# A change to a kernel

A Trainium2 kernel in Tile. Each change is traced through the code before it is run; then its result is given, and at the end why.

## The inputs

From the reference program:

~~~python
D_MODEL = 1024
BATCH = 1
SEQ = 512
DEPTH = 2
N_MIXERS = 2
HEAD_DIM = 128
N_MAIN_HEADS = 12
N_MEM_HEADS = 4
N_MEM = 256
INNER = (N_MAIN_HEADS + N_MEM_HEADS) * HEAD_DIM
MAIN_W = N_MAIN_HEADS * HEAD_DIM
MEM_W = N_MEM_HEADS * HEAD_DIM
RET_KEY_DIM = HEAD_DIM // 2
BLOCK_Q = 128
RET_CHUNK = 128
ROPE_BASE = 10000.0
EPS = 1e-6
NEG = -1e30
FOX_IN = 3 * MAIN_W + N_MAIN_HEADS + MEM_W + INNER
RET_IN = 2 * N_MAIN_HEADS * RET_KEY_DIM + MAIN_W + MEM_W + INNER
N_FOX = len(range(0, DEPTH, N_MIXERS))
N_RET = len(range(1, DEPTH, N_MIXERS))
kernel_name = "fox_retention_interleaved_hybrid"
_drawn_inputs = setup_inputs
def setup_inputs(seed: int = 0) -> dict:
    key = jax.random.key(seed)
    ks = jax.random.split(key, 10)
    f32 = jnp.float32
    x = jax.random.normal(ks[0], (BATCH, SEQ, D_MODEL), f32)
    mem = jax.random.normal(ks[1], (BATCH, N_MEM, D_MODEL), f32)
    norm_g = 1.0 + 0.02 * jax.random.normal(ks[2], (DEPTH, D_MODEL), f32)
    fox_w_in = jax.random.normal(ks[3], (N_FOX, D_MODEL, FOX_IN), f32) * D_MODEL ** -0.5
    fox_b_f = 3.0 + 0.5 * jax.random.normal(ks[4], (N_FOX, N_MAIN_HEADS), f32)
    ret_w_in = jax.random.normal(ks[5], (N_RET, D_MODEL, RET_IN), f32) * D_MODEL ** -0.5
    mem_norm_g = 1.0 + 0.02 * jax.random.normal(ks[6], (D_MODEL,), f32)
    w_mem_kv = jax.random.normal(ks[7], (DEPTH, D_MODEL, 2 * MEM_W), f32) * D_MODEL ** -0.5
    w_out = jax.random.normal(ks[8], (DEPTH, INNER, D_MODEL), f32) * INNER ** -0.5
    final_norm_g = 1.0 + 0.02 * jax.random.normal(ks[9], (D_MODEL,), f32)
    return {"x": x, "mem": mem, "norm_g": norm_g, "fox_w_in": fox_w_in, "fox_b_f": fox_b_f,
            "ret_w_in": ret_w_in, "mem_norm_g": mem_norm_g, "w_mem_kv": w_mem_kv,
            "w_out": w_out, "final_norm_g": final_norm_g}
def setup_inputs(seed=0):
    import zlib
    import numpy as np
    out = dict(_drawn_inputs(seed))
    spreads = {}
    factors = {'norm_g': 2.703, 'mem_norm_g': 8.0, 'final_norm_g': 2.846}
    for name, (base, spread) in spreads.items():
        noise = np.random.default_rng([zlib.crc32(name.encode()), seed]).standard_normal(out[name].shape)
        drawn = base * np.exp(spread * noise) if base else spread * noise
        out[name] = __import__('jax').numpy.asarray(drawn.astype(out[name].dtype))
    for name, factor in factors.items():
        out[name] = (out[name] * factor).astype(out[name].dtype)
    return out
~~~

## The kernel

This version passes the check below. Parts that the changes do not touch are left out, as marked.

~~~python
from contextlib import ExitStack, contextmanager
import math
import concourse.bass as bass
import concourse.tile as tile
from concourse import mybir
from concourse._compat import with_exitstack
F32 = mybir.dt.float32
F32R = mybir.dt.float32r
I32 = mybir.dt.int32
AF = mybir.ActivationFunctionType
ALU = mybir.AluOpType
PSUM = bass.MemoryType.PSUM
DRAM = bass.MemoryType.DRAM
D = 1024
S = 512
NMEM = 256
EPS = 1e-6
NEG_SCALE = -1.0 / math.sqrt(128.0)
BIG = 1e30
BUFS = dict(raw=4, w=4, qk=10, sqs=2, vv=7, gg=8, sz=2, pT=1, dd=5, p=2, cbc=2, km=6, acc=3, s=2, at=3)
TAGS = dict(acc="acc", s="s", t="at", o="at")
MANUAL = ("PE",)
TLS = False
PRIO = (-1, 0, -1, 4)
PBASE = 1000
SPAN5 = 17
SPAN5F = 16
XSQ = 4.3
H0 = 2.6
WARM = 13
MAXK = 1.4
WT = 1088
@with_exitstack
def tile_hybrid(ctx, tc, x_in, xT_in, mem_in, memT_in, g_cols, norm_g, fin_g, b_f, wv0, wp, index, consts, cosT, sinT, dec, out):
    nc = tc.nc
    P = 128
    KD = D // P
    NT = S // P
    cst = ctx.enter_context(tc.tile_pool(name="cst", bufs=1))
    xp = ctx.enter_context(tc.tile_pool(name="xp", bufs=1))
    wpool = ctx.enter_context(tc.tile_pool(name="wpool", bufs=BUFS["w"]))
    work = ctx.enter_context(tc.tile_pool(name="work", bufs=2))
    small = ctx.enter_context(tc.tile_pool(name="small", bufs=4))
    dram = ctx.enter_context(tc.tile_pool(name="dram", bufs=1, space=DRAM))
    psum = ctx.enter_context(tc.tile_pool(name="psum", bufs=1, space=PSUM))
    def ps_at(kind, shape, dt, name):
        tag = TAGS[kind]
        return psum.tile(shape, dt, name=name, tag=tag, bufs=BUFS[tag])
    V, A, G, PE = nc.vector, nc.scalar, nc.gpsimd, nc.tensor
    def mm_group(ps, terms):
        n = len(terms)
        for i, (l, r) in enumerate(terms):
            PE.matmul(ps, lhsT=l, rhs=r, start=(i == 0), stop=(i == n - 1))
    def split3(lh, ll, rh, rl):
        return [(lh, rh), (lh, rl), (ll, rh)]
# ... lines 56 to 58 left out
    def due(chunk):
        saved = tc.cur_priority
        tc.cur_priority = PBASE + int(chunk * 100)
        yield
        tc.cur_priority = saved
    def tile_(tag, shape, dt=F32):
        return work.tile(shape, dt, name=tag, bufs=BUFS[tag])
    csb = cst.tile([P, P], F32, name="csb")
    gc = cst.tile([P, 2 * KD], F32, name="gc")
    rbm = cst.tile([P, NMEM], F32, name="rbm")
    ident = csb[:, 0:P]
    ones = cst.tile([P, P], F32R, name="ones")
    nhalf = cst.tile([P, 1], F32, name="nhalf")
    G.memset(nhalf, -0.5)
    eps_t = cst.tile([P, 1], F32, name="eps_t")
    G.memset(eps_t, EPS)
    xt = [xp.tile([P, D], F32, name=f"x{t}") for t in range(NT)]
    hH = xp.tile([P, KD, S], F32R, name="hH")
    hL = xp.tile([P, KD, S], F32R, name="hL")
    km_d = [dram.tile([P, 2, NMEM], F32, name=f"kmd{h}") for h in range(4)]
    vm_d = [dram.tile([P, 2, 512], F32, name=f"vmd{i}") for i in range(2)]
    c_d = dram.tile([12, S], F32, name="c_d")
    st = {}
    def load(ap, tag="vv"):
        t = tile_(tag, [P, D])
        nc.sync.dma_start(out=t, in_=ap)
        return t
    def load_g(ap):
        return load(ap.partition_broadcast(P))
    order = []
    raws, pieces = {}, {}
    nload, nprep = [0], [0]
    def is_v0(key):
        return key[:3] == (0, "v", 0)
    def load_piece():
        i = nload[0]
        if i < len(order):
            key = order[i]
            raw = wpool.tile([P, WT], F32, name="raw", bufs=BUFS["raw"])
            if is_v0(key):
                nc.sync.dma_start(out=raw[:, :1072], in_=wv0[index[key]])
            else:
                nc.sync.dma_start(out=raw[:, :1024], in_=wp[index[key]])
            raws[key] = raw
            nload[0] += 1
    def prep_piece(between=()):
        i = nprep[0]
        if i < len(order):
            key = order[i]
            n = 1072 if is_v0(key) else 1024
            raw = raws.pop(key)
            H = wpool.tile([P, WT], F32R, name="wH", bufs=BUFS["w"])
            L = wpool.tile([P, WT], F32R, name="wL", bufs=BUFS["w"])
            if i == 0:
                V.tensor_copy(out=H[:, :512], in_=raw[:, :512])
                A.copy(out=H[:, 512:n], in_=raw[:, 512:n])
                for f in between:
                    f()
            else:
                A.copy(out=H[:, :n], in_=raw[:, :n])
            V.tensor_tensor(out=L[:, :n], in0=raw[:, :n], in1=H[:, :n].bitcast(F32), op=ALU.subtract)
            pieces[key] = (H, L)
            nprep[0] += 1
            load_piece()
    def retire(*keys):
        for k in keys:
            pieces.pop(k)
            with due(first_use.get(order[min(nprep[0], len(order) - 1)], 0) + PRIO[2]):
                prep_piece()
    retired = []
    def flush_retired():
        retire(*retired)
        retired.clear()
    def split_to(dH, dL, src, scale=None):
        if scale is None:
            A.copy(out=dH, in_=src)
            V.tensor_tensor(out=dL, in0=src, in1=dH.bitcast(F32), op=ALU.subtract)
        else:
            A.activation(dH, src, AF.Copy, scale=scale)
            V.scalar_tensor_tensor(out=dL, in0=src, scalar=scale, in1=dH.bitcast(F32), op0=ALU.mult, op1=ALU.subtract)
    def split_new(tag, src, scale=None):
        H, L = tile_(tag, [P, 512], F32R), tile_(tag, [P, 512], F32R)
        split_to(H, L, src, scale)
        return H, L
    def acc_tile():
        return ps_at("acc", [P, 512], F32, name="acc")
    def rstd_of(src, junk, name):
        ss = small.tile([P, 1], F32, name="ss")
        r = small.tile([P, 1], F32, name="rstd")
        r2 = small.tile([P, 1], F32, name=name, bufs=1)
        A.activation(junk, src, AF.Square, accum_out=ss)
        G.tensor_scalar(out=r, in0=ss, scalar1=1.0 / D, scalar2=EPS, op0=ALU.mult, op1=ALU.add)
        G.tensor_tensor(out=r2, in0=r, in1=nhalf, op=ALU.pow)
        return r2
    def spread(rs, dst):
        pb = ps_at("t", [P, 4, P], F32, name="pt")
        for i, r in enumerate(rs):
            PE.matmul(pb[:, i, :], lhsT=r.to_broadcast([P, P]), rhs=ident, start=True, stop=True)
        n = len(rs)
        A.copy(out=dst[:, :n * P], in_=pb[:, :n, :].rearrange("p n c -> p (n c)"))
    def normed(src, g, dst):
        ss = small.tile([P, 1], F32, name="ss")
        r = small.tile([P, 1], F32, name="rstd")
        r2 = small.tile([P, 1], F32, name="rstd2")
        junk = tile_("vv", [P, D]) if dst is src else dst
        A.activation(junk, src, AF.Square, accum_out=ss)
        G.tensor_scalar(out=r, in0=ss, scalar1=1.0 / D, scalar2=EPS, op0=ALU.mult, op1=ALU.add)
        G.tensor_tensor(out=r2, in0=r, in1=nhalf, op=ALU.pow)
        V.scalar_tensor_tensor(out=dst, in0=src, scalar=r2, in1=g, op0=ALU.mult, op1=ALU.mult)
    def transposes(xn, dests):
        for hf in range(2):
            pt = ps_at("t", [P, 4, P], F32, name="pt")
            for k in range(4):
                c = (hf * 4 + k) * P
                PE.transpose(pt[:, k, :], xn[:, c:c + P], ident)
            for dH, dL, ks in dests(hf):
                split_to(dH, dL, pt[:, ks, :])
    def norm_gen(t, g_key):
        xn = tile_("vv", [P, D])
        normed(xt[t], st[g_key], xn)
        yield
        transposes(xn, lambda hf: [(hH[:, hf * 4:hf * 4 + 4, t * P:(t + 1) * P],
                                    hL[:, hf * 4:hf * 4 + 4, t * P:(t + 1) * P], slice(0, 4))])
        yield
    def f_T(key, done):
        box = {}
        def part(i):
            H, L = pieces[key]
            if i == 0:
                box["ps"] = acc_tile()
            n = 0
            for a, b in ((H, hH), (H, hL), (L, hH)):
                for k in range(KD):
                    if n // 12 == i:
                        PE.matmul(box["ps"], lhsT=a[:, k * P:(k + 1) * P], rhs=b[:, k, :], start=(n == 0), stop=(n == 23))
                    n += 1
            if i == 1:
                done(box["ps"])
                retire(key)
        return [([key], lambda: part(0)), ([], lambda: part(1))]
    def f_q(l, kind, h, scale):
        def done(ps):
            st[l, kind, h] = split_new("qk", ps, scale)
        return f_T((l, kind, h), done)
    def f_z(l, h):
        def done(ps):
            sz = tile_("sz", [P, 512])
            A.activation(sz, ps, AF.Tanh, scale=0.5)
            V.scalar_tensor_tensor(out=sz, in0=sz, scalar=1.0, in1=ps, op0=ALU.add, op1=ALU.mult)
            st[l, "z", h] = sz
        return f_T((l, "z", h), done)
    def f_rot(l, kind, pr):
        def done(ps):
            r, sw = tile_("dd", [P, 512]), tile_("dd", [P, 512])
# ... lines 213 to 216 left out
            with due(now[0] + PRIO[3]):
# ... lines 218 to 220 left out
                for u in range(2):
                    a, b = slice(u * 64, u * 64 + 64), slice(64 - u * 64, 128 - u * 64)
                    H = tile_("qk", [P, 512], F32R)
# ... lines 224 to 227 left out
                    else:
                        L = tile_("qk", [P, 512], F32R)
# ... lines 230 to 234 left out
    def f_v(l, pr):
        keys = [(l, "v", pr, i) for i in range(2)]
        first = l == 0 and pr == 0
        n = 268 if first else 256
        per = 1 if first else 2
        box = {}
        def part(t):
            if t == 0:
                st[l, "v", pr] = [tile_("vv", [P, 4, 256], F32R) for _ in range(2)]
                if first:
                    st["fl"] = small.tile([P, NT, 12], F32, name="fl", bufs=1)
            vH, vL = st[l, "v", pr]
            if t % per == 0:
                box["ps"] = acc_tile()
            ps, u = box["ps"], t % per
            terms = []
            for i, key in enumerate(keys):
                H, L = pieces[key]
                for k4 in range(4):
                    k = i * 4 + k4
                    terms += split3(hH[:, k, t * P:(t + 1) * P], hL[:, k, t * P:(t + 1) * P],
                                    H[:, k4 * n:(k4 + 1) * n], L[:, k4 * n:(k4 + 1) * n])
            mm_group(ps[:, u * 256:u * 256 + n], terms)
            if u == per - 1:
                src = ps[:, :per * 256].rearrange("p (u c) -> p u c", u=per)
                split_to(vH[:, t + 1 - per:t + 1, :], vL[:, t + 1 - per:t + 1, :], src)
                if first:
                    V.tensor_tensor(out=st["fl"][:, t, :], in0=ps[:, 256:268], in1=bfb, op=ALU.add)
            if t == NT - 1:
                retire(*keys)
        return [(keys if t == 0 else [], lambda t=t: part(t)) for t in range(NT)]
    def f_v2(l, prs):
        keys = [(l, "v2", prs[0], i) for i in range(4)]
        box = {}
        def part(t, hf):
            if (t, hf) == (0, 0):
                for pr in prs:
                    st[l, "v", pr] = [tile_("vv", [P, 4, 256], F32R) for _ in range(2)]
            if hf == 0:
                box["ps"] = acc_tile()
            ps = box["ps"]
            ts = slice(t * P, (t + 1) * P)
            for i in (2 * hf, 2 * hf + 1):
                H, L = pieces[keys[i]]
                for k2 in range(2):
                    k, c = 2 * i + k2, slice(k2 * 512, (k2 + 1) * 512)
                    for n, (a, b) in enumerate(split3(hH[:, k, ts], hL[:, k, ts], H[:, c], L[:, c])):
                        PE.matmul(ps, lhsT=a, rhs=b, start=(k == 0 and n == 0), stop=(k == KD - 1 and n == 2))
                if t == NT - 1:
                    retire(keys[i])
            if hf:
                for u, pr in enumerate(prs):
                    vH, vL = st[l, "v", pr]
                    split_to(vH[:, t, :], vL[:, t, :], ps[:, u * 256:(u + 1) * 256])
        return [(keys[2 * hf:2 * hf + 2] if t == 0 else [], lambda t=t, hf=hf: part(t, hf)) for t in range(NT) for hf in range(2)]
    def out_terms(l, pc, heads, t, c0=0, c1=512):
        H, L = pc
        terms = []
        for k2, h in enumerate(heads):
            gH, gL = st[l, "g", h]
            c = slice(k2 * 512 + c0, k2 * 512 + c1)
            terms += split3(gH[:, t * P:(t + 1) * P], gL[:, t * P:(t + 1) * P], H[:, c], L[:, c])
        return terms
    def add_x(ps, t, c0, c1):
        dst = xt[t][:, c0:c1]
        V.tensor_tensor(out=dst, in0=ps, in1=dst, op=ALU.add)
    def out_block(l, pcs, heads, t, hf):
        ps = acc_tile()
        mm_group(ps, sum([out_terms(l, pc, heads[2 * i:2 * i + 2], t) for i, pc in enumerate(pcs)], []))
        add_x(ps, t, hf * 512, hf * 512 + 512)
    def f_out(l, pairs):
        heads = [h for pr in pairs for h in (pr * 2, pr * 2 + 1)]
        res = []
        for hf in range(2):
            keys = [(l, "o", pr, hf) for pr in pairs]
            step = 3 - len(pairs)
            for t in range(0, NT, step):
                def fn(t=t, hf=hf, keys=keys):
                    for t2 in range(t, t + step):
                        out_block(l, [pieces[k] for k in keys], heads, t2, hf)
                    if t + step == NT:
                        retire(*keys)
                res.append((keys if t == 0 else [], fn))
        return res
    def f_out_last(l, prs, after, fine=False):
        keys = [(l, "o", pr, hf) for hf in range(2) for pr in prs]
        blocks = [(t, c, c + 512) for t in range(NT) for c in (0, 512)]
# ... lines 322 to 325 left out
        def terms(t, c0, c1):
            o = c0 // 512
            return sum([out_terms(l, pieces[l, "o", pr, o], (pr * 2, pr * 2 + 1), t, c0 - o * 512, c1 - o * 512) for pr in prs], [])
        def begin(blk):
            ps = acc_tile()[:, :blk[2] - blk[1]]
            for i, (a, b) in enumerate(terms(*blk)[:early]):
                PE.matmul(ps, lhsT=a, rhs=b, start=(i == 0), stop=False)
            opened[blk] = ps
        def finish(blk):
            ps = opened.pop(blk)
            for i, (a, b) in enumerate(terms(*blk)[early:]):
                PE.matmul(ps, lhsT=a, rhs=b, start=False, stop=(i == 2))
            add_x(ps, *blk)
            after(*blk)
        def fn(t):
            if t == 0:
                for b in ((blocks[0], blocks[2], blocks[1]) if len(prs) > 1 else blocks[:3]):
                    begin(b)
                flush_tail()
            for blk in blocks:
                if blk[0] == t:
                    if blk not in opened:
                        begin(blk)
                    finish(blk)
            if t == NT - 1:
                retired.extend(keys)
        return [(keys if t == 0 else [], lambda t=t: fn(t)) for t in range(NT)]
    def f_km(l, h):
        key = (l, "km", h)
        def fn():
            H, L = pieces[key]
            mT = st["mT"]
            ps = acc_tile()
            terms = []
            for w, c in ((H, 0), (H, 1), (L, 0)):
                for k in range(KD):
                    terms.append((w[:, k * P:(k + 1) * P], mT[k][c]))
            mm_group(ps[:, :NMEM], terms)
            kt = tile_("km" if l == 0 else "qk", [P, 2, NMEM], F32R)
            kn = tile_("dd", [P, 512])
            V.tensor_tensor(out=kn[:, :NMEM], in0=ps[:, :NMEM], in1=rbm, op=ALU.mult)
            split_to(kt[:, 0, :], kt[:, 1, :], kn[:, :NMEM])
            st[l, "km", h] = kt
            retire(key)
        return [([key], fn)]
    def f_vm(l, plan, first=False):
        box = {}
        seen = {}
        def part(steps, final):
            mT = st["mT"]
            if first and steps[0][0] == 0:
                H, L = pieces[l, "vm", 0]
                for _, b in steps:
                    box[b] = acc_tile()
                for w, halves in ((H, (0, 1)), (L, (0,))):
                    for _, b in steps:
                        for k2 in range(2):
                            for c in halves:
                                PE.matmul(box[b], lhsT=mT[k2][c][:, b * P:(b + 1) * P], rhs=w[:, k2 * 512:(k2 + 1) * 512],
                                          start=(w is H and k2 == 0 and c == 0), stop=False)
                retire((l, "vm", 0))
                steps = []
            for i, b in steps:
                H, L = pieces[l, "vm", i]
                if b not in box:
                    box[b] = acc_tile()
                n = 0
                for k2 in range(2):
                    k = 2 * i + k2
                    for a, w in split3(mT[k][0][:, b * P:(b + 1) * P], mT[k][1][:, b * P:(b + 1) * P],
                                       H[:, k2 * 512:(k2 + 1) * 512], L[:, k2 * 512:(k2 + 1) * 512]):
                        PE.matmul(box[b], lhsT=a, rhs=w, start=(i == 0 and n == 0), stop=(i == 3 and n == 5))
                        n += 1
                seen[i] = seen.get(i, 0) + 1
                if seen[i] == 2:
                    retire((l, "vm", i))
            if final:
                if l == 1:
                    vm = [t[:, :1024].rearrange("p (b c) -> p b c", b=2) for t in pt_tiles()]
                else:
                    vm = [tile_("vv", [P, 2, 512], F32R) for _ in range(2)]
                for b in range(2):
                    split_to(vm[0][:, b, :], vm[1][:, b, :], box[b], st["mr"][b])
                st[l, "vm"] = vm
        res, used = [], set()
        for steps in plan:
            keys = [(l, "vm", i) for i, _ in steps if i not in used]
            keys = list(dict.fromkeys(keys))
            used.update(i for i, _ in steps)
            res.append((keys, lambda steps=steps, f=steps is plan[-1]: part(steps, f)))
        return res
    def spill():
        for h in range(4):
            nc.sync.dma_start(out=km_d[h], in_=st[1, "km", h].bitcast(F32))
        for c in range(2):
            nc.sync.dma_start(out=vm_d[c], in_=st[1, "vm"][c].bitcast(F32))
    def km_load():
        for h in range(4):
            kt = tile_("km", [P, 2, NMEM], F32R)
            G.dma_start(out=kt, in_=km_d[h])
            st[1, "km", h] = kt
        for nm, ap in (("cos", cosT), ("sin", sinT)):
            st[nm] = tile_("km", [P, 512])
            nc.sync.dma_start(out=st[nm], in_=ap)
    def vm_load():
        vm = [tile_("vv", [P, 2, 512], F32R) for _ in range(2)]
        for c in range(2):
            G.dma_start(out=vm[c], in_=vm_d[c])
        st[1, "vm"] = vm
    def gate(l, h, o_ps):
        sz = st[l, "z", h]
        V.scalar_tensor_tensor(out=sz, in0=o_ps, scalar=0.5, in1=sz, op0=ALU.mult, op1=ALU.mult)
        st[l, "g", h] = split_new("gg", sz)
    def pt_tiles():
        return [work.tile([P, 1664], F32R, name=n, bufs=BUFS["pT"]) for n in ("pTH", "pTL")]
    def g_mem(l, h):
        qH, qL = st[l, "qm", h]
        km = st[l, "km", h]
        vH, vL = st[l, "vm"]
        ps = {}
        def score(ii):
            s = ps_at("s", [P, 2, 256], F32, name="s")
            for u in range(2):
                c = (ii * 2 + u) * P
                mm_group(s[:, u, :], split3(qH[:, c:c + P], qL[:, c:c + P], km[:, 0, :], km[:, 1, :]))
            nm = small.tile([P, 2], F32, name="nm")
            V.tensor_reduce(out=nm, in_=s, op=ALU.min, axis=mybir.AxisListType.X)
            p = tile_("p", [P, 2, 256])
            sm = small.tile([P, 2], F32, name="sm")
            for u in range(2):
                A.activation(p[:, u, :], s[:, u, :], AF.Exp, bias=nm[:, u:u + 1], scale=-1.0, accum_out=sm[:, u:u + 1])
            rs = small.tile([P, 2], F32, name="rs")
# ... lines 458 to 461 left out
        def trans(ii):
            p = ps[ii]
            pt = ps_at("t", [P, 2, 2, P], F32, name="pt")
            for u in range(2):
                for m in range(2):
                    PE.transpose(pt[:, m, u, :], p[:, u, m * P:(m + 1) * P], ident)
            c = slice(ii * 256, (ii + 1) * 256)
            split_to(pHv[:, :, c], pLv[:, :, c], pt.rearrange("p m u c -> p m (u c)"))
# ... lines 470 to 488 left out
    PTB = [0, 384, 768, 1152]
    def pv(o, v, u, pH, pL, js):
        vH, vL = v
        for j in js:
            c = slice(PTB[j] + j * P, PTB[j] + S)
            for i, (a, b) in enumerate(split3(vH[:, j, u * P:(u + 1) * P], vL[:, j, u * P:(u + 1) * P], pH[:, c], pL[:, c])):
                PE.matmul(o[:, j * P:], lhsT=a, rhs=b, start=(j == 0 and i == 0), stop=(j == NT - 1 and i == 2))
    def g_fox(l, h):
        pr, u = h // 2, h % 2
        ctm = st["ctm"]
        ps = {}
        cbc = tile_("cbc", [P, 512])
        nc.sync.dma_start(out=cbc, in_=c_d[h:h + 1, :].broadcast_to([P, S]))
        def score(i):
# ... lines 503 to 505 left out
            dd = tile_("dd", [P, 512])
# ... lines 507 to 511 left out
            nm = small.tile([P, 1], F32, name="nm")
# ... lines 513 to 515 left out
            sm = small.tile([P, 1], F32, name="sm")
            A.activation(p[:, :n], dd[:, :n], AF.Exp, bias=nm, scale=-1.0, accum_out=sm)
            rs = small.tile([P, 1], F32, name="rs")
# ... lines 519 to 521 left out
        def trans(i):
            p = ps[i]
            pt = ps_at("t", [P, 4, P], F32, name="pt")
            for j in range(i + 1):
                PE.transpose(pt[:, j, :], p[:, j * P:(j + 1) * P], ident)
            c0 = min(i, 1) * P
            view = [T[:, c0:c0 + 1536].rearrange("p (j r) -> p j r", r=384)[:, :i + 1, i * P - c0:(i + 1) * P - c0]
                    for T in (pH, pL)]
            split_to(view[0], view[1], pt[:, :i + 1, :])
# ... lines 531 to 550 left out
    def g_ret(l, h):
# ... lines 552 to 555 left out
        def score(j):
            qH, qL = st[l, "q", h]
            k = st[l, "k", h][:, j * P:(j + 1) * P]
            n = S - j * P
            s = ps_at("s", [P, 512], F32, name="s")
            mm_group(s[:, :n], [(k, qH[:, j * P:]), (k, qL[:, j * P:])])
            p = tile_("p", [P, 512])
            V.tensor_tensor(out=p[:, :n], in0=s[:, :n], in1=dtab[:, :n], op=ALU.mult)
            c = slice(PTB[j] + j * P, PTB[j] + S)
            split_to(pH[:, c], pL[:, c], p[:, :n])
# ... lines 566 to 573 left out
        sq = tile_("p", [P, 512])
# ... lines 575 to 588 left out
        mm_group(sb, [(ones, x) for x in parts])
        y, t = tile_("dd", [P, 512]), tile_("dd", [P, 512])
        A.activation(y, sb, AF.Abs_reciprocal_sqrt, bias=eps_t, scale=1.0 / 128)
        A.activation(t, y, AF.Square)
        V.scalar_tensor_tensor(out=t, in0=sb, scalar=128 * EPS, in1=t, op0=ALU.add, op1=ALU.mult)
        if pr < 5:
            V.scalar_tensor_tensor(out=y, in0=t, scalar=-384.0, in1=y, op0=ALU.add, op1=ALU.mult)
        yield
        sz = st[l, "z", h]
        V.scalar_tensor_tensor(out=sz, in0=o, scalar=-0.25 / 128, in1=sz, op0=ALU.mult, op1=ALU.mult)
        V.tensor_tensor(out=sz, in0=sz, in1=y, op=ALU.mult)
        if pr == 5:
            V.scalar_tensor_tensor(out=sz, in0=t, scalar=-384.0, in1=sz, op0=ALU.add, op1=ALU.mult)
        st[l, "g", h] = split_new({4: "km", 5: "qk"}.get(pr, "gg"), sz)
        yield
    def g_forget():
        def sm(name, dt=F32):
            return small.tile([P, NT, 12], dt, name=name, bufs=1)
        fl = st["fl"]
        ab, e, d, s2, lf = sm("ab"), sm("fe"), sm("fd"), sm("fs2"), sm("lf")
        V.tensor_scalar(out=ab, in0=fl, scalar1=-1.0, scalar2=None, op0=ALU.mult)
        V.tensor_tensor(out=ab, in0=ab, in1=fl, op=ALU.max)
        A.activation(e, ab, AF.Exp, scale=-1.0)
        V.tensor_scalar(out=d, in0=e, scalar1=2.0, scalar2=None, op0=ALU.add)
        V.reciprocal(out=d, in_=d)
        V.tensor_tensor(out=d, in0=d, in1=e, op=ALU.mult)
        V.tensor_tensor(out=s2, in0=d, in1=d, op=ALU.mult)
        V.tensor_scalar(out=e, in0=s2, scalar1=1.0 / 17, scalar2=None, op0=ALU.mult)
        for c in (15, 13, 11, 9, 7, 5, 3):
            V.scalar_tensor_tensor(out=e, in0=e, scalar=1.0 / c, in1=s2, op0=ALU.add, op1=ALU.mult)
        V.scalar_tensor_tensor(out=e, in0=e, scalar=1.0, in1=d, op0=ALU.add, op1=ALU.mult)
        V.tensor_scalar(out=fl, in0=fl, scalar1=0.0, scalar2=None, op0=ALU.min)
        V.scalar_tensor_tensor(out=lf, in0=e, scalar=-2.0, in1=fl, op0=ALU.mult, op1=ALU.add)
        lH, lL = sm("lH", F32R), sm("lL", F32R)
        split_to(lH, lL, lf)
        yield
        ps = ps_at("t", [P, NT, 12], F32, name="pt")
        for i, l in enumerate((lH, lL)):
            PE.matmul(ps, lhsT=tri, rhs=l, start=(i == 0), stop=False)
        for sft in range(1, NT):
            for i, l in enumerate((lH, lL)):
                PE.matmul(ps[:, sft:, :], lhsT=ones, rhs=l[:, :NT - sft, :], start=False, stop=(sft == NT - 1 and i == 1))
        ctm = sm("ctm")
        V.tensor_copy(out=ctm, in_=ps)
        st["ctm"] = ctm
        yield
        pc = ps_at("t", [P, NT, P], F32, name="pt")
        for t in range(NT):
            PE.transpose(pc[:12, t, :], ctm[:, t, :], ident)
        cT = tile_("dd", [P, 512])
        A.copy(out=cT[:12, :], in_=pc[:12].rearrange("p t c -> p (t c)"))
        nc.sync.dma_start(out=c_d, in_=cT[:12, :])
        yield
    OFF = dict(
        mem=(0, 1, 2, 3, 5, 6),
        fox=(0, 1, 2, 3, 4, 5, 7, 8),
        ret=(0, 1, 2, 3, 5, 6, 8, 9),
        retn=(0, 1, 2, 3, 5, 6, 8.8, 9.8),
        ret2=(0, 1, 2, 3, 5, 6, 8.8, 12),
        forget=(0, 2, 3),
        norm=(0, 2),
        memr=(0, 2.4),
        xload=(0, 1, 2, 3),
        xsq=(0, 1, 2, 3, 4.2, 5.4),
        h0=(0, 1, 2, 3),
    )
    GEN = dict(mem=g_mem, fox=g_fox, ret=g_ret, retn=g_ret, ret2=g_ret, forget=g_forget, norm=norm_gen, memr=lambda: memr_gen(), xload=lambda: xload_gen(),
               xsq=lambda: xsq_gen(), h0=lambda: h0_gen())
    cycles = []
    tail_jobs = []
    def flush_tail():
        for f in tail_jobs:
            f()
        tail_jobs.clear()
    def cycle(fillers, jobs=(), start=None, mode=None, last=False):
        cycles.append((fillers, jobs, start, mode, last))
    def attn_jobs(kind, l, heads, gap, base=0.0):
        return [(kind, (l, h), base + i * gap) for i, h in enumerate(heads)]
    def start_mem():
        nc.scalar.dma_start(out=gc, in_=g_cols)
        src = [tile_("vv", [P, 4, NMEM]) for _ in range(2)]
        rows = [tile_("vv", [P, D]) for _ in range(2)]
        nc.sync.dma_start(out=src[0], in_=memT_in[0])
        load_piece()
        nc.sync.dma_start(out=src[1], in_=memT_in[1])
        for _ in range(BUFS["raw"] - 1):
            load_piece()
        nc.sync.dma_start(out=csb, in_=consts[:, 0:P])
        st["ones"] = tile_("dd", [P, P])
        nc.sync.dma_start(out=st["ones"], in_=consts[:, 2 * P:3 * P])
        for b in range(2):
            nc.sync.dma_start(out=rows[b], in_=mem_in[b * P:(b + 1) * P, :])
        st["msrc"], st["mrows"] = src, rows
        mT = [[tile_("gg", [P, 2, NMEM], F32R) for _ in range(2)] for _ in range(4)]
        st["mTt"] = mT
        st["mT"] = [(m[0][:, k, :], m[1][:, k, :]) for m in mT for k in range(2)]
    def mem_split(k):
        dH, dL = st["mT"][k]
        split_to(dH, dL, st["msrc"][k // 4][:, k % 4, :], gc[:, k:k + 1])
    def first_splits():
        ends = []
        for k in range(2):
            (dH, dL), src, g = st["mT"][k], st["msrc"][0][:, k, :], gc[:, k:k + 1]
            A.activation(dH, src, AF.Copy, scale=g)
            ends.append(lambda dH=dH, dL=dL, src=src, g=g: V.scalar_tensor_tensor(
                out=dL, in0=src, scalar=g, in1=dH.bitcast(F32), op0=ALU.mult, op1=ALU.subtract))
        prep_piece(ends)
    def memr_gen():
        A.copy(out=ones, in_=st["ones"])
        st["mr"] = [rstd_of(st["mrows"][b], st["mrows"][b], f"mr{b}") for b in range(2)]
        yield
        spread(st["mr"], rbm)
        yield
    def xload_gen():
        st["xT"] = []
        for i in range(4):
            t = tile_("vv", [P, 2, S])
            nc.sync.dma_start(out=t, in_=xT_in[i])
            st["xT"].append(t)
            yield
    def xsq_gen():
        acc = None
        for i in range(4):
            for u in range(2):
                sq = tile_("p", [P, 512])
                A.activation(sq, st["xT"][i][:, u, :], AF.Square)
                if acc is None:
                    acc = sq
                else:
                    new = tile_("sqs", [P, 512])
                    G.tensor_tensor(out=new, in0=acc, in1=sq, op=ALU.add)
                    acc = new
            yield
        parts = split_new("dd", acc)
        yield
        sb = ps_at("s", [P, 512], F32, name="s")
        mm_group(sb, [(ones, x) for x in parts])
        y, t = tile_("cbc", [P, 512]), tile_("cbc", [P, 512])
        A.activation(y, sb, AF.Abs_reciprocal_sqrt, bias=eps_t, scale=1.0 / D)
        A.activation(t, y, AF.Square)
        V.scalar_tensor_tensor(out=t, in0=sb, scalar=D * EPS, in1=t, op0=ALU.add, op1=ALU.mult)
        V.scalar_tensor_tensor(out=y, in0=t, scalar=-3.0 * D, in1=y, op0=ALU.add, op1=ALU.mult)
        A.activation(y, y, AF.Copy, scale=-0.5 / D)
        st["xrb"] = y
        yield
    def h0_gen():
        for i in range(4):
            for u in range(2):
                k = 2 * i + u
                hn = tile_("dd", [P, 512])
                V.scalar_tensor_tensor(out=hn, in0=st["xT"][i][:, u, :], scalar=gc[:, KD + k:KD + k + 1],
                                       in1=st["xrb"], op0=ALU.mult, op1=ALU.mult)
                split_to(hH[:, k, :], hL[:, k, :], hn)
            yield
    def x_load():
        for t in range(NT):
            nc.sync.dma_start(out=xt[t], in_=x_in[t * P:(t + 1) * P, :])
    def build_layer(l):
        late = []
        M = "fox" if l == 0 else "ret"
        fq = (lambda pr: f_q(0, "q", pr * 2, NEG_SCALE) + f_q(0, "k", pr * 2, None) +
              f_q(0, "q", pr * 2 + 1, NEG_SCALE) + f_q(0, "k", pr * 2 + 1, None)) if l == 0 else (
              lambda pr: f_rot(1, "q", pr) + f_rot(1, "k", pr))
        qm = [f_q(l, "qm", h, NEG_SCALE) for h in range(4)]
        cycle(f_v(l, 0) + qm[0] + qm[1], start=("lead", l))
        f0 = fq(0)
        cycle(f_z(l, 12) + f_z(l, 13) + qm[2] + qm[3] + (f0[:2] if l else []),
              attn_jobs("mem", l, (0, 1), 4) + ([] if l else [("forget", (), 0)]), start=("mem", l))
        cycle((f0[2:] if l else []) + f_z(l, 14) + f_z(l, 15) + ([] if l else f0), attn_jobs("mem", l, (2, 3), 4),
              mode=6 if l else None)
        v2 = {pr: f_v2(l, (pr, pr + 1)) for pr in (1, 3)}
        for pr in range(6):
            f = v2[pr][4:] if pr in v2 else []
            z0, z1 = f_z(l, pr * 2), f_z(l, pr * 2 + 1)
            nq = fq(pr + 1) if pr < 5 else []
            if pr == 0:
                f = f + z0 + z1 + nq[:-2] + f_out(l, (6, 7)) + nq[-2:] + v2[1][:4]
            elif pr in (2, 4):
                o = f_out(l, (pr - 2, pr - 1))
                if pr == 2:
                    f = f + z0 + z1 + nq[:-2] + o + nq[-2:] + v2[3][:4]
                elif l == 0:
                    f = f + z0 + z1 + nq[:4] + o[:4] + nq[4:] + o[4:]
                else:
                    f, late = z0 + z1 + nq + o[:4], o[4:]
            elif pr == 5:
                f = f_v(l, 5) + (z0 + z1 + f_out(l, (4,)) if l == 0 else z0 + late + z1)
            elif l == 0:
                f = f + z0 + z1 + nq
            else:
                f = f + nq + z0 + z1
            heads = (pr * 2, pr * 2 + 1)
            if l == 0:
                cycle(f, attn_jobs("fox", l, heads, 6), mode=SPAN5F if pr == 5 else None, last=pr == 5)
            else:
                base = 4 if pr == 0 else 0
                cycle(f, attn_jobs("ret2" if pr in (1, 3) else "retn" if pr < 5 else "ret", l, heads, 7, base),
                      mode=SPAN5 if pr == 5 else 14 + base, last=pr == 5)
    cycle(f_vm(1, [[(i, 0), (i, 1)] for i in range(4)], first=True) +
          sum([f_km(1, h) for h in range(4)], []), [("memr", (), 1.5), ("xload", (), 0.5), ("xsq", (), XSQ)], mode=8)
    cycle(sum([f_km(0, h) for h in range(4)], []) + f_vm(0, [[(i, 0), (i, 1)] for i in range(4)]),
          [("h0", (), H0)], start="x", mode=9)
    build_layer(0)
    cycle(f_out_last(0, (5,), lambda *a: None), [("norm", (t, ("g", 1)), t + 0.5) for t in range(NT)],
          start="l1", mode=4)
    build_layer(1)
    fin = {}
    def after1(t, c0, c1):
        last = t == NT - 1
        rows = slice(t * P, (t + 1) * P)
        src, g = xt[t][:, c0:c1], st["g", 2]
        if c0 == 0:
            fin[t] = tile_("vv", [P, D])
        y = fin[t]
        def one(name):
            return small.tile([P, 1], F32, name=name, bufs=4)
        junk = tile_("dd", [P, 512])[:, :c1 - c0]
        if last and c0 > 0:
            r = one("rstdf")
            prev = fin[t, "r"]
            V.tensor_tensor_reduce(out=junk, in0=src, in1=src, scale=1.0 / D, scalar=prev, op0=ALU.mult, op1=ALU.add, accum_out=r)
            fin[t, "r"] = r
            if c1 < D:
                return
            r2 = one("rstd2")
            G.tensor_tensor(out=r2, in0=r, in1=nhalf, op=ALU.pow)
            for c in (512, 768):
                V.scalar_tensor_tensor(out=y[:, c:c + 256], in0=xt[t][:, c:c + 256], scalar=r2, in1=g[:, c:c + 256],
                                       op0=ALU.mult, op1=ALU.mult)
                nc.sync.dma_start(out=out[rows, c:c + 256], in_=y[:, c:c + 256])
            A.activation(y[:, :512], y[:, :512], AF.Copy, scale=r2)
            A.dma_start(out=out[rows, :512], in_=y[:, :512])
            return
        ss = one("ss")
        A.activation(junk, src, AF.Square, scale=1.0 / 32, accum_out=ss)
        if "pend" in fin:
            fin.pop("pend")()
        r = one("rstdf")
        G.tensor_tensor(out=r, in0=ss, in1=fin[t, "r"] if c0 else eps_t, op=ALU.add)
        fin[t, "r"] = r
        if last:
            V.tensor_tensor(out=y[:, :512], in0=src, in1=g[:, :512], op=ALU.mult)
        if c0 == 0:
            return
        r2 = one("rstd2")
        G.tensor_tensor(out=r2, in0=r, in1=nhalf, op=ALU.pow)
        def scale():
            V.scalar_tensor_tensor(out=y, in0=xt[t], scalar=r2, in1=g, op0=ALU.mult, op1=ALU.mult)
            nc.sync.dma_start(out=out[rows, :], in_=y)
        fin["pend"] = scale
    cycle(f_out_last(1, (4, 5), after1, fine=True), start="end")
    nchunk = 0
    for fillers, *_ in cycles:
        for keys, _ in fillers:
            order.extend(keys)
            first_use.update((key, nchunk) for key in keys)
            nchunk += 1
    def emit():
# ... lines 847 to 849 left out
        warm = tile_("dd", [P, 512], F32R)
        V.memset(warm.bitcast(F32), 0.0)
        A.activation(small.tile([P, 1], F32, name="ss"), eps_t, AF.Copy, scale=1.0)
# ... lines 853 to 864 left out
        for ci, (fillers, jobs, start, mode, last) in enumerate(cycles):
# ... lines 866 to 868 left out
                tro = tile_("dd", [P, P])
# ... lines 870 to 885 left out
            for kind, args, base in jobs:
                box = {}
                def step(kind=kind, args=args, box=box):
                    if "g" not in box:
                        box["g"] = GEN[kind](*args)
                    with due(now[0] + PRIO[0]):
                        next(box["g"])
# ... lines 893 to 915 left out
    tri = cst.tile([P, P], F32R, name="tri")
    bfb = cst.tile([P, 12], F32, name="bfb")
# ... lines 918 to 922 left out
def _tcols(w, c):
    return w[:, c:c + 128].reshape(8, 128, 128).transpose(1, 0, 2).reshape(128, 1024)
def _vcols(w, cols, kper):
    import numpy as np
    a = np.concatenate([w[:, c0:c1] for c0, c1 in cols], axis=1)
    n = a.shape[1]
    a = a.reshape(8 // kper, kper, 128, n).transpose(0, 2, 1, 3)
    return [x.reshape(128, kper * n) for x in a]
def _orows(w, pr, hf):
    return _cat([w[h * 128:(h + 1) * 128, hf * 512:(hf + 1) * 512] for h in (pr * 2, pr * 2 + 1)])
def _cat(xs):
    import numpy as np
    return np.concatenate(xs, axis=1)
def kernel(x, mem, norm_g, fox_w_in, fox_b_f, ret_w_in, mem_norm_g, w_mem_kv, w_out, final_norm_g):
    import numpy as np
    import concourse.bacc as bacc
    from concourse.bass_utils import run_bass_kernel_spmd
    fw, rw = np.asarray(fox_w_in)[0], np.asarray(ret_w_in)[0]
    kvw, wo = np.asarray(w_mem_kv), np.asarray(w_out)
    pcs, index = [], {}
    def add(a, *key):
        index[key] = len(pcs)
        pcs.append(a)
    wv0 = _vcols(fw, [(3072, 3328), (4608, 4620)], 4)
    for l, w, q0, k0, v0, m0, z0 in ((0, fw, 0, 1536, 3072, 4620, 5132), (1, rw, 0, 768, 1536, 3072, 3584)):
        for h in range(4):
            add(_tcols(kvw[l], h * 128), l, "km", h)
            add(_tcols(w, m0 + h * 128), l, "qm", h)
        for i, a in enumerate(_vcols(kvw[l], [(512, 1024)], 2)):
            add(a, l, "vm", i)
        for h in range(16):
            add(_tcols(w, z0 + h * 128), l, "z", h)
        for h in range(12 if l == 0 else 6):
            add(_tcols(w, q0 + h * 128), l, "q", h)
            add(_tcols(w, k0 + h * 128), l, "k", h)
        for pr in range(6):
            if l == 0 and pr == 0:
                index[(0, "v", 0, 0)], index[(0, "v", 0, 1)] = 0, 1
                continue
            if pr in (1, 3):
                for i, a in enumerate(_vcols(w, [(v0 + pr * 256, v0 + pr * 256 + 512)], 2)):
                    add(a, l, "v2", pr, i)
            elif pr in (0, 5):
                for i, a in enumerate(_vcols(w, [(v0 + pr * 256, v0 + pr * 256 + 256)], 4)):
                    add(a, l, "v", pr, i)
        for pr in range(8):
            for hf in range(2):
                add(_orows(wo[l], pr, hf), l, "o", pr, hf)
    wp = np.stack(pcs)
    pos = np.arange(512, dtype=np.float32)
    inv = (1.0 / (np.float32(10000.0) ** (np.arange(32, dtype=np.float32) / np.float32(32)))).astype(np.float32)
    ang = (inv[:, None] * pos[None, :]).astype(np.float32)
    cos, sin = np.cos(ang), np.sin(ang)
    cosT = np.concatenate([cos] * 4, axis=0).astype(np.float32)
    sinT = np.concatenate([-sin, sin] * 2, axis=0).astype(np.float32)
    lg = np.log1p(-np.exp2(-5.0 - np.arange(12, dtype=np.float64)))
    diff = np.arange(512)[None, :] - np.arange(128)[:, None]
    dec = np.where(diff[None] >= 0, 0.125 * np.exp(lg[:, None, None] * np.maximum(diff, 0)[None]), 0.0).astype(np.float32)
    idx = np.arange(128)
    consts = np.concatenate([np.eye(128), (idx[:, None] <= idx[None, :]).astype(np.float64), np.ones((128, 128))],
                            axis=1).astype(np.float32)
    xs, ms = np.asarray(x)[0], np.asarray(mem)[0]
    xT = xs.T.reshape(4, 2, 128, 512).transpose(0, 2, 1, 3)
    memT = ms.T.reshape(2, 4, 128, 256).transpose(0, 2, 1, 3)
    gcols = np.stack([np.asarray(mem_norm_g), np.asarray(norm_g)[0]]).reshape(16, 128).T
    ins = [("x", xs), ("xT", xT), ("mem", ms), ("memT", memT), ("gcols", gcols), ("norm_g", np.asarray(norm_g)),
           ("final_norm_g", np.asarray(final_norm_g)),
           ("fox_b_f", np.asarray(fox_b_f)[0]), ("wv0", np.stack(wv0)), ("wp", wp),
           ("consts", consts), ("cosT", cosT), ("sinT", sinT), ("dec", dec)]
    nc = bacc.Bacc("TRN2", target_bir_lowering=False, num_devices=1, dynamic_dma_scratch_size=4096)
    arrays, aps = {}, []
    for name, a in ins:
        a = np.ascontiguousarray(a)
        arrays[f"in_{name}_dram"] = a
        aps.append(nc.dram_tensor(f"in_{name}_dram", a.shape, mybir.dt.from_np(a.dtype), kind="ExternalInput").ap())
    o = nc.dram_tensor("out_0_dram", (512, 1024), F32, kind="ExternalOutput").ap()
    xa, xta, ma, mta, gca, ng, fg, bf, v0, wpa, ca, ct, st, de = aps
    with tile.TileContext(nc, schedule_with_timeline_sim=TLS) as tc:
        tile_hybrid(tc, xa, xta, ma, mta, gca, ng, fg, bf, v0, wpa, index, ca, ct, st, de, o)
    r = run_bass_kernel_spmd(nc, [arrays], core_ids=[0])
    return r.results[0]["out_0_dram"][None]
~~~

## The check

Each version is built for the chip and then run in the instruction-level simulator with its race detector on. The run must end, and the outputs must be finite and agree with the reference within bounds. A version can fail by a data race, a semaphore race, a deadlock, NaN or inf, wrong values, a read of memory that it has not written, or a refusal by the build. The simulator fills memory that was never written with NaN and refuses most reads of bytes that still belong to an earlier tile. Tile gives a tile its slot at its first write; tiles of one tag take their slots in the order in which the code first writes them, while other ready work may be reordered; a deadlock over slots is found when the kernel is built.

## Change 1, to the kernel above

~~~diff
--- before.py
+++ after.py
@@ -31,7 +31,7 @@
 MAXK = 1.4
 WT = 1088
 @with_exitstack
-def tile_hybrid(ctx, tc, x_in, xT_in, mem_in, memT_in, g_cols, norm_g, fin_g, b_f, wv0, wp, index, consts, cosT, sinT, dec, out):
+def tile_hybrid(ctx, tc, x_in, xT_in, memT_in, g_cols, norm_g, fin_g, b_f, wv0, wp, index, consts, cosT, sinT, dec, out):
     nc = tc.nc
     P = 128
     KD = D // P
@@ -97,6 +97,9 @@
             raw = wpool.tile([P, WT], F32, name="raw", bufs=BUFS["raw"])
             if is_v0(key):
                 nc.sync.dma_start(out=raw[:, :1072], in_=wv0[index[key]])
+            elif i == 0:
+                for c in (0, 512):
+                    nc.sync.dma_start(out=raw[:, c:c + 512], in_=wp[index[key], :, c:c + 512])
             else:
                 nc.sync.dma_start(out=raw[:, :1024], in_=wp[index[key]])
             raws[key] = raw
@@ -361,29 +364,36 @@
                 for k in range(KD):
                     terms.append((w[:, k * P:(k + 1) * P], mT[k][c]))
             mm_group(ps[:, :NMEM], terms)
-            kt = tile_("km" if l == 0 else "qk", [P, 2, NMEM], F32R)
-            kn = tile_("dd", [P, 512])
-            V.tensor_tensor(out=kn[:, :NMEM], in0=ps[:, :NMEM], in1=rbm, op=ALU.mult)
-            split_to(kt[:, 0, :], kt[:, 1, :], kn[:, :NMEM])
-            st[l, "km", h] = kt
             retire(key)
+            def finish():
+                kt = tile_("km" if l == 0 else "qk", [P, 2, NMEM], F32R)
+                kn = tile_("dd", [P, 512])
+                V.tensor_tensor(out=kn[:, :NMEM], in0=ps[:, :NMEM], in1=rbm, op=ALU.mult)
+                split_to(kt[:, 0, :], kt[:, 1, :], kn[:, :NMEM])
+                st[l, "km", h] = kt
+            if (l, h) == (1, 0):
+                st["kmfin"] = finish
+            else:
+                finish()
         return [([key], fn)]
     def f_vm(l, plan, first=False):
         box = {}
         seen = {}
         def part(steps, final):
             mT = st["mT"]
-            if first and steps[0][0] == 0:
-                H, L = pieces[l, "vm", 0]
-                for _, b in steps:
-                    box[b] = acc_tile()
+            if first and steps[0][0] < 2:
+                i = steps[0][0]
+                H, L = pieces[l, "vm", i]
+                if i == 0:
+                    for _, b in steps:
+                        box[b] = ps_at("s", [P, 512], F32, name="s")
                 for w, halves in ((H, (0, 1)), (L, (0,))):
-                    for _, b in steps:
-                        for k2 in range(2):
+                    for k2 in range(2):
+                        for _, b in steps:
                             for c in halves:
-                                PE.matmul(box[b], lhsT=mT[k2][c][:, b * P:(b + 1) * P], rhs=w[:, k2 * 512:(k2 + 1) * 512],
-                                          start=(w is H and k2 == 0 and c == 0), stop=False)
-                retire((l, "vm", 0))
+                                PE.matmul(box[b], lhsT=mT[2 * i + k2][c][:, b * P:(b + 1) * P], rhs=w[:, k2 * 512:(k2 + 1) * 512],
+                                          start=(i == 0 and w is H and k2 == 0 and c == 0), stop=False)
+                retire((l, "vm", i))
                 steps = []
             for i, b in steps:
                 H, L = pieces[l, "vm", i]
@@ -400,13 +410,18 @@
                 if seen[i] == 2:
                     retire((l, "vm", i))
             if final:
-                if l == 1:
-                    vm = [t[:, :1024].rearrange("p (b c) -> p b c", b=2) for t in pt_tiles()]
+                def finish():
+                    if l == 1:
+                        vm = [t[:, :1024].rearrange("p (b c) -> p b c", b=2) for t in pt_tiles()]
+                    else:
+                        vm = [tile_("vv", [P, 2, 512], F32R) for _ in range(2)]
+                    for b in range(2):
+                        split_to(vm[0][:, b, :], vm[1][:, b, :], box[b], st["mr"][b])
+                    st[l, "vm"] = vm
+                if first:
+                    st["vmfin"] = finish
                 else:
-                    vm = [tile_("vv", [P, 2, 512], F32R) for _ in range(2)]
-                for b in range(2):
-                    split_to(vm[0][:, b, :], vm[1][:, b, :], box[b], st["mr"][b])
-                st[l, "vm"] = vm
+                    finish()
         res, used = [], set()
         for steps in plan:
             keys = [(l, "vm", i) for i, _ in steps if i not in used]
@@ -647,7 +662,7 @@
         ret2=(0, 1, 2, 3, 5, 6, 8.8, 12),
         forget=(0, 2, 3),
         norm=(0, 2),
-        memr=(0, 2.4),
+        memr=(0, 2.6, 3.6),
         xload=(0, 1, 2, 3),
         xsq=(0, 1, 2, 3, 4.2, 5.4),
         h0=(0, 1, 2, 3),
@@ -667,18 +682,17 @@
     def start_mem():
         nc.scalar.dma_start(out=gc, in_=g_cols)
         src = [tile_("vv", [P, 4, NMEM]) for _ in range(2)]
-        rows = [tile_("vv", [P, D]) for _ in range(2)]
-        nc.sync.dma_start(out=src[0], in_=memT_in[0])
+        nc.sync.dma_start(out=src[0][:, :2, :], in_=memT_in[0, :, :2, :])
+        load_piece()
+        nc.sync.dma_start(out=src[0][:, 2:, :], in_=memT_in[0, :, 2:, :])
         load_piece()
         nc.sync.dma_start(out=src[1], in_=memT_in[1])
-        for _ in range(BUFS["raw"] - 1):
-            load_piece()
         nc.sync.dma_start(out=csb, in_=consts[:, 0:P])
         st["ones"] = tile_("dd", [P, P])
         nc.sync.dma_start(out=st["ones"], in_=consts[:, 2 * P:3 * P])
-        for b in range(2):
-            nc.sync.dma_start(out=rows[b], in_=mem_in[b * P:(b + 1) * P, :])
-        st["msrc"], st["mrows"] = src, rows
+        for _ in range(BUFS["raw"] - 2):
+            load_piece()
+        st["msrc"] = src
         mT = [[tile_("gg", [P, 2, NMEM], F32R) for _ in range(2)] for _ in range(4)]
         st["mTt"] = mT
         st["mT"] = [(m[0][:, k, :], m[1][:, k, :]) for m in mT for k in range(2)]
@@ -695,9 +709,30 @@
         prep_piece(ends)
     def memr_gen():
         A.copy(out=ones, in_=st["ones"])
-        st["mr"] = [rstd_of(st["mrows"][b], st["mrows"][b], f"mr{b}") for b in range(2)]
+        sq = [tile_("vv", [P, 4, NMEM]) for _ in range(2)]
+        for i in range(2):
+            A.activation(sq[i], st["msrc"][i], AF.Square)
+        G.tensor_tensor(out=sq[0], in0=sq[0], in1=sq[1], op=ALU.add)
+        G.tensor_tensor(out=sq[0][:, :2, :], in0=sq[0][:, :2, :], in1=sq[0][:, 2:, :], op=ALU.add)
+        G.tensor_tensor(out=sq[0][:, 0, :], in0=sq[0][:, 0, :], in1=sq[0][:, 1, :], op=ALU.add)
+        sh = tile_("dd", [P, 2, NMEM], F32R)
+        split_to(sh[:, 0, :], sh[:, 1, :], sq[0][:, 0, :])
+        yield
+        pb = ps_at("t", [P, 2, 16], F32, name="pt")
+        ss2 = small.tile([P, 2, 1], F32, name="ss2", bufs=1)
+        st["mr"] = []
+        for b in range(2):
+            mm_group(pb[:, b, :], [(sh[:, c, b * P:(b + 1) * P], ones[:, :16]) for c in range(2)])
+        A.copy(out=ss2, in_=pb[:, :, 0:1])
+        for b in range(2):
+            r, r2 = small.tile([P, 1], F32, name="rstd"), small.tile([P, 1], F32, name=f"mr{b}", bufs=1)
+            G.tensor_scalar(out=r, in0=ss2[:, b, :], scalar1=1.0 / D, scalar2=EPS, op0=ALU.mult, op1=ALU.add)
+            G.tensor_tensor(out=r2, in0=r, in1=nhalf, op=ALU.pow)
+            st["mr"].append(r2)
+        st["vmfin"]()
         yield
         spread(st["mr"], rbm)
+        st["kmfin"]()
         yield
     def xload_gen():
         st["xT"] = []
@@ -785,7 +820,7 @@
                 cycle(f, attn_jobs("ret2" if pr in (1, 3) else "retn" if pr < 5 else "ret", l, heads, 7, base),
                       mode=SPAN5 if pr == 5 else 14 + base, last=pr == 5)
     cycle(f_vm(1, [[(i, 0), (i, 1)] for i in range(4)], first=True) +
-          sum([f_km(1, h) for h in range(4)], []), [("memr", (), 1.5), ("xload", (), 0.5), ("xsq", (), XSQ)], mode=8)
+          sum([f_km(1, h) for h in range(4)], []), [("memr", (), 1.2), ("xload", (), 0.5), ("xsq", (), XSQ)], mode=8)
     cycle(sum([f_km(0, h) for h in range(4)], []) + f_vm(0, [[(i, 0), (i, 1)] for i in range(4)]),
           [("h0", (), H0)], start="x", mode=9)
     build_layer(0)
@@ -985,7 +1020,7 @@
     xT = xs.T.reshape(4, 2, 128, 512).transpose(0, 2, 1, 3)
     memT = ms.T.reshape(2, 4, 128, 256).transpose(0, 2, 1, 3)
     gcols = np.stack([np.asarray(mem_norm_g), np.asarray(norm_g)[0]]).reshape(16, 128).T
-    ins = [("x", xs), ("xT", xT), ("mem", ms), ("memT", memT), ("gcols", gcols), ("norm_g", np.asarray(norm_g)),
+    ins = [("x", xs), ("xT", xT), ("memT", memT), ("gcols", gcols), ("norm_g", np.asarray(norm_g)),
            ("final_norm_g", np.asarray(final_norm_g)),
            ("fox_b_f", np.asarray(fox_b_f)[0]), ("wv0", np.stack(wv0)), ("wp", wp),
            ("consts", consts), ("cosT", cosT), ("sinT", sinT), ("dec", dec)]
@@ -996,8 +1031,8 @@
         arrays[f"in_{name}_dram"] = a
         aps.append(nc.dram_tensor(f"in_{name}_dram", a.shape, mybir.dt.from_np(a.dtype), kind="ExternalInput").ap())
     o = nc.dram_tensor("out_0_dram", (512, 1024), F32, kind="ExternalOutput").ap()
-    xa, xta, ma, mta, gca, ng, fg, bf, v0, wpa, ca, ct, st, de = aps
+    xa, xta, mta, gca, ng, fg, bf, v0, wpa, ca, ct, st, de = aps
     with tile.TileContext(nc, schedule_with_timeline_sim=TLS) as tc:
-        tile_hybrid(tc, xa, xta, ma, mta, gca, ng, fg, bf, v0, wpa, index, ca, ct, st, de, o)
+        tile_hybrid(tc, xa, xta, mta, gca, ng, fg, bf, v0, wpa, index, ca, ct, st, de, o)
     r = run_bass_kernel_spmd(nc, [arrays], core_ids=[0])
     return r.results[0]["out_0_dram"][None]
~~~

### Trace

1. Diff walk.
   - `mem_in` and the `ms` input go from the signature, `ins` and `aps` unpacking.
   - `load_piece` splits the first piece into two 512-column DMAs (tag `raw`).
   - `f_km` puts its evacuation in `finish`; for (1, 0) it is stored as `st["kmfin"]` (tags `acc`, `qk`, `dd`).
   - `f_vm` with `first` takes accumulators from tag `s`, treats pieces 0 and 1 in the reordered form, and stores `st["vmfin"]`.
   - `memr` gets three steps, offsets (0, 2.6, 3.6), base 1.2.
   - `start_mem` drops `rows`, splits the `src[0]` load and reorders loads.
   - `memr_gen` computes the norm from `msrc`: two `vv`, one `dd`, one `t`, and the new small tile `ss2`.

2. Signature. The call passes `xa, xta, mta, gca, ...` against `x_in, xT_in, memT_in, g_cols, ...`. `ins` now has 13 entries: x, xT, memT, gcols, norm_g, final_norm_g, fox_b_f, wv0, wp, consts, cosT, sinT, dec. The unpacking has 13 names in that order. No printed line still reads `mem_in` or `mrows`. Matched.

3. First piece. `order[0]` is `(1, "vm", 0)`, as the first cycle begins with `f_vm(1, ...)`. Its width is 1024, and columns 0:512 and 512:1024 cover it. `prep_piece` reads `raw[:, :512]`, `raw[:, 512:n]` and then all of `:n`, each dependent on the DMA that wrote it. `start_mem` calls `load_piece` 1 + 1 + (4 - 2) = 4 times, equal to the four `raw` slots.

4. `src[0]` halves. `[:, :2, :]` and `[:, 2:, :]` cover all four k rows, and source shapes [128, 2, 256] match. `first_splits` reads k = 0, 1 from the first half. The squares read all four and therefore depend on both.

5. Does the reordered accumulation keep the sum? For i = 0, w = H, k2 = 0, each b gets c = 0 with start true and c = 1 with start false. k2 = 1 follows with no start, then L with c = 0. Each k gets hi·H, lo·H and hi·L, the same three terms as `split3`. For i = 1 the operand is `mT[2 * i + k2]`, so k = 2, 3, start false throughout. Pieces 2 and 3 use the old loop: start needs i == 0 and is false, stop at i = 3, n = 5. `box` holds b = 0, 1 in two different banks, so a start on one cannot clear the other's bits; the Trainium skill states the clear is confined to the bank of the output. `retire` pops pieces 0 and 1 once each; `seen` handles 2 and 3. The sum holds.

6. Can the two `s` banks starve anyone? `s` has 2 slots, both held from chunk 0 until `vmfin`. The next printed `s` user is `sb` in `xsq_gen`, step five, at 4.3 + 4.2 = 8.5. `vmfin` runs at 1.2 + 2.6 = 3.8. The warm-up lines are left out; any tile they take comes before chunk 0 and can be freed without it. PSUM totals acc 3 + s 2 + at 3 = 8 banks, unchanged.

7. Are `vmfin` and `kmfin` stored before they are called? The step loop is left out, so positions come from the old code. Its `spread` step stood at 1.5 + 2.4 = 3.9 and had to precede chunk 4, which reads `rbm`; its first step at 1.5 had to precede chunk 3. With mode 8 over 8 chunks, a chunk takes one unit. If chunk i is at i or slightly after, chunk 3 precedes 3.8 and chunk 4 precedes 4.8, while chunk 5 comes after 4.8. So `vmfin` exists at 3.8, `kmfin` at 4.8, and `rbm` is written by `spread` just before `kmfin` and before km (1, 1). The exact dispatch rule is unseen; the printed numbers fit it.

8. Held tiles. The km (1, 0) `acc` is held from chunk 4 to 4.8, leaving two of three. `retire(key)` before `finish` pops the weight and prepares the next one; `finish` uses `ps`, `rbm` and new tiles. `spread` needs `mr`, whose producers are the 3.8 matmuls and then G; none waits on the held bank. `st[1, "km", 0]` and `st[1, "vm"]` are set before the second cycle, so `spill` finds them.

9. `vv` slots, 7. First writes in order: src0, src1, xT0 (0.5), sq0, sq1 (1.2), xT1 (1.5), xT2 (2.5) make seven. xT3 (3.5) needs one freed. sq1 frees after the first G add and sq0 after the `sh` split, and neither depends on xT3. The src tiles free after their splits and squares. No cycle appears.

10. `dd` slots, 5: `st["ones"]`, warm, then `sh` [P, 2, 256] = 2048 bytes. `warm` and `ones` have their readers ahead, and `sh` frees after the step-two matmuls. `kn` comes later. The `gg` count of 8 for `mT` is untouched.

11. Norm values. `memT` is `(2, 128, 4, 256)`, so `src[i][p, k, m]` is mem[m, (4i + k)·128 + p]. The splits write `mT`, so `msrc` stays unscaled by the gain. Squares of both halves are added, folded 4 to 2 to 1, and the ones matmul sums the 128 partitions: output row m is the full sum over 1024. Then 1/D, EPS and power -0.5 follow as in `rstd_of`. The hi/lo split of `sq` keeps rounding small.

12. Operands. `sh` and `ones` are both F32R; `ones` is written by `A.copy` at the top of the same generator. The lhsT is [128, 128] and the rhs [128, 16]. Output `pb[:, b, :]` is fp32 with 16 columns at byte 0 or 64. Could group 1's start spoil group 0? Group 0 has stopped by then, and only bits are cleared, not data, so its values stay readable. `ss2` [P, 2, 1] matches `pb[:, :, 0:1]`; ScalarE may read PSUM. GpSimd reads only SBUF (`ss2`, `sq`, `r`, `nhalf`), never PSUM. Its in-place adds stay in each core's own partitions.

13. Space, bytes per partition. cst 2752; xp 49152; wpool 12 × 4352 = 52224; qk 20480, sqs 4096, vv 28672, gg 16384, sz 4096, pT 13312, dd 10240, p 4096, cbc 4096, km 12288. That sums to 221888. Limit: about 225,100 with the 4096 scratch requested, leaving about 3,200. Printed small tags: ss, rstd, rstd2, nm, sm, rs, rstdf at 128 each = 896; fl 192; mr0 and mr1 64; eight forget tiles at 192 = 1536; 2688 together. `ss2` adds 32, giving 2720. Around 500 remain, less whatever the hidden lines use; nothing printed exhausts it.

14. `pTH`/`pTL` in `vmfin` are first written later than before, but still ahead of the second cycle and any attention job. The code order of that tag is unchanged.

15. Weighing. No wrong term, unwritten read or slot cycle follows from the printed lines. The riskiest new access is the deferred evacuation of the two `s` banks at 3.8, closed by `sb` first appearing at 8.5 and by `vmfin` reading tracked tiles after the stop at i = 3. The remaining doubt is the unseen dispatch of step offsets and hidden small tiles. A pass is forecast.

Verdict before the run: it passes the check (chance of passing: 89 in 100).

### Result

The version passed the check. It also gave the right result on a Trainium2 chip.

## Why change 1 passed

A near version read memory that it had not written, or went out of bounds:

~~~text
RuntimeError: Attempt to read data for sbuf tensor rbm_77 (id: 8) accessed memory that's uninitialized
~~~

From that version to this one:

~~~diff
--- before.py
+++ after.py
@@ -365,10 +365,15 @@
                     terms.append((w[:, k * P:(k + 1) * P], mT[k][c]))
             mm_group(ps[:, :NMEM], terms)
-            kt = tile_("km" if l == 0 else "qk", [P, 2, NMEM], F32R)
-            kn = tile_("dd", [P, 512])
-            V.tensor_tensor(out=kn[:, :NMEM], in0=ps[:, :NMEM], in1=rbm, op=ALU.mult)
-            split_to(kt[:, 0, :], kt[:, 1, :], kn[:, :NMEM])
-            st[l, "km", h] = kt
             retire(key)
+            def finish():
+                kt = tile_("km" if l == 0 else "qk", [P, 2, NMEM], F32R)
+                kn = tile_("dd", [P, 512])
+                V.tensor_tensor(out=kn[:, :NMEM], in0=ps[:, :NMEM], in1=rbm, op=ALU.mult)
+                split_to(kt[:, 0, :], kt[:, 1, :], kn[:, :NMEM])
+                st[l, "km", h] = kt
+            if (l, h) == (1, 0):
+                st["kmfin"] = finish
+            else:
+                finish()
         return [([key], fn)]
     def f_vm(l, plan, first=False):
@@ -728,4 +733,5 @@
         yield
         spread(st["mr"], rbm)
+        st["kmfin"]()
         yield
     def xload_gen():
~~~

The easiest break was the trace order of `rbm`'s write and its first read. `memr` now ends at 1.2 + 3.6 = 4.8, where `spread(st["mr"], rbm)` writes `rbm`. The first cycle's fillers are four `vm` chunks (0 to 3) and then km (1, 0) as chunk 4, so that chunk is traced before the write. Tile takes dependencies from the code's order, so a read traced before the write gets no edge to it.

The near version did the `in1=rbm` multiply inside chunk 4, and the simulator reported `rbm_77` as "uninitialized". Two things change from it to this version. `retire(key)` now stands before the evacuation, which pops the weight piece and prepares the next one. The multiply is now wrapped in `finish`, stored as `st["kmfin"]` for (1, 0), and called right after `spread`; this is the part that removes the early read of `rbm`. Km (1, 1) in chunk 5 comes after 4.8 and runs `finish()` at once.

The same holds for `vmfin`, called at 3.8, after chunk 3 stored it and after `st["mr"]` was filled. The dispatch lines are left out, but the near version's message agrees with chunk 4 preceding the 4.8 step. The deciding rule, that the read must be traced after the write, comes from the code order and the message, and the Trainium skill is not needed for it.

The trace in hindsight. The forecast was right. Step 7 decided it: it placed chunk 4 before 4.8 and chunk 5 after, and saw `rbm` written just before `kmfin`. Step 6 is false in "step five, at 4.3 + 4.2 = 8.5": `xsq_gen` yields four times in its loop and once after `split_new`, so `sb` is in the sixth step, at 4.3 + 5.4 = 9.7. Step 15 repeats it in "first appearing at 8.5"; it is 9.7. Step 15 also names the `s` banks as riskiest, while the near version broke at `rbm`. Steps 7, 10 and 13 leaned on left-out lines (dispatch, warm-up tiles, hidden small tiles); the pass settles the dispatch order and that everything fits.

To carry over. When a producer step is moved later among interleaved filler chunks, list each consumer chunk by position and check that every one traced before the producer has its read deferred until after the write.
